# GLA chain: PE transposes of keys and gated outputs moved to DMA crossbar transposes, with new SBUF staging buffers

A Trainium2 kernel in raw Bass for eight cores, reviewed for correctness before it was run.

## The reference

~~~python
import jax, jax.numpy as jnp
from jax import lax
import numpy as np
D_MODEL = 2048
BATCH = 8
SEQ = 2048
DEPTH = 1
HEAD_DIM = 64
N_Q_HEADS = D_MODEL // HEAD_DIM
N_KV_HEADS = 4
GQA_GROUP = N_Q_HEADS // N_KV_HEADS
WINDOW = 128
GLA_HEADS = 4
GLA_DK = (D_MODEL // 2) // GLA_HEADS
GLA_DV = D_MODEL // GLA_HEADS
GLA_GATE_RANK = 16
GLA_GATE_NORMALIZER = 16.0
GLA_CHUNK = 64
FFN_HIDDEN = ((8 * D_MODEL // 3 + 255) // 256) * 256
RMS_EPS = 1e-6
MASK_VALUE = -1e30
IN_WIDTHS = (
    N_Q_HEADS * HEAD_DIM,
    N_KV_HEADS * HEAD_DIM,
    N_KV_HEADS * HEAD_DIM,
    GLA_HEADS * GLA_DK,
    GLA_HEADS * GLA_DK,
    GLA_HEADS * GLA_DV,
    GLA_GATE_RANK,
    GLA_HEADS * GLA_DV,
    D_MODEL,
    D_MODEL,
)
D_IN = sum(IN_WIDTHS)
kernel_name = "hybrid_swa_sink_gla_swiglu_block"
def _rmsnorm(x, w):
    xf = x.astype(jnp.float32)
    y = xf * lax.rsqrt(jnp.mean(xf * xf, axis=-1, keepdims=True) + RMS_EPS)
    return (y * w.astype(jnp.float32)).astype(x.dtype)
def _split_offsets():
    offs, acc = [], 0
    for w in IN_WIDTHS[:-1]:
        acc += w
        offs.append(acc)
    return offs
def _swa_sink_attention(q, k, v, sinks):
    B, T = q.shape[0], q.shape[1]
    nb = T // WINDOW
    qb = q.reshape(B, nb, WINDOW, N_KV_HEADS, GQA_GROUP, HEAD_DIM)
    kb = k.reshape(B, nb, WINDOW, N_KV_HEADS, HEAD_DIM)
    vb = v.reshape(B, nb, WINDOW, N_KV_HEADS, HEAD_DIM)
    k_prev = jnp.concatenate([jnp.zeros_like(kb[:, :1]), kb[:, :-1]], axis=1)
    v_prev = jnp.concatenate([jnp.zeros_like(vb[:, :1]), vb[:, :-1]], axis=1)
    kk = jnp.concatenate([k_prev, kb], axis=2)
    vv = jnp.concatenate([v_prev, vb], axis=2)
    s = jnp.einsum('bnqhgd,bnkhd->bhgnqk', qb, kk).astype(jnp.float32) * (HEAD_DIM ** -0.5)
    qi = jnp.arange(WINDOW)[:, None]
    ki = jnp.arange(2 * WINDOW)[None, :]
    rel = qi + WINDOW - ki
    band = (rel >= 0) & (rel < WINDOW)
    blk = jnp.arange(nb)[:, None, None]
    mask = band[None] & ((blk > 0) | (ki[None] >= WINDOW))
    s = jnp.where(mask, s, MASK_VALUE)
    sink = sinks.astype(jnp.float32).reshape(N_KV_HEADS, GQA_GROUP)[None, :, :, None, None, None]
    sink = jnp.broadcast_to(sink, s.shape[:-1] + (1,))
    p = jax.nn.softmax(jnp.concatenate([s, sink], axis=-1), axis=-1)[..., :-1]
    o = jnp.einsum('bhgnqk,bnkhd->bnqhgd', p.astype(vv.dtype), vv)
    return o.reshape(B, T, N_Q_HEADS * HEAD_DIM)
def _gla(q, k, v, log_a):
    B, T = q.shape[0], q.shape[1]
    nc = T // GLA_CHUNK
    def chunk(t, d):
        return t.astype(jnp.float32).reshape(B, nc, GLA_CHUNK, GLA_HEADS, d).transpose(0, 3, 1, 2, 4)
    qc = chunk(q, GLA_DK) * (GLA_DK ** -0.5)
    kc = chunk(k, GLA_DK)
    vc = chunk(v, GLA_DV)
    g = jnp.cumsum(chunk(log_a, GLA_DK), axis=3)
    g_last = g[..., -1:, :]
    q_dec = qc * jnp.exp(g)
    k_inv = kc * jnp.exp(-g)
    k_to_end = kc * jnp.exp(g_last - g)
    causal = jnp.tril(jnp.ones((GLA_CHUNK, GLA_CHUNK), dtype=bool))
    att = jnp.where(causal, jnp.einsum('bhnid,bhnjd->bhnij', q_dec, k_inv), 0.0)
    o_intra = jnp.einsum('bhnij,bhnjv->bhniv', att, vc)
    upd = jnp.einsum('bhnjd,bhnjv->bhndv', k_to_end, vc)
    decay = jnp.exp(g_last[..., 0, :])
    def step(state, inp):
        d_c, u_c = inp
        return d_c[..., None] * state + u_c, state
    s0 = jnp.zeros((B, GLA_HEADS, GLA_DK, GLA_DV), jnp.float32)
    _, s_prev = lax.scan(step, s0, (jnp.moveaxis(decay, 2, 0), jnp.moveaxis(upd, 2, 0)))
    s_prev = jnp.moveaxis(s_prev, 0, 2)
    o_inter = jnp.einsum('bhnid,bhndv->bhniv', q_dec, s_prev)
    o = o_intra + o_inter
    return o.transpose(0, 2, 3, 1, 4).reshape(B, T, GLA_HEADS, GLA_DV)
def setup_inputs(seed: int = 0) -> dict:
    key = jax.random.key(seed)
    ks = jax.random.split(key, 14)
    f32 = jnp.float32
    def normal(k, shape, scale):
        return jax.random.normal(k, shape, f32) * scale
    return {
        "x": jax.random.normal(ks[0], (BATCH, SEQ, D_MODEL), f32),
        "norm1_w": 1.0 + normal(ks[1], (DEPTH, D_MODEL), 0.02),
        "w_in": normal(ks[2], (DEPTH, D_MODEL, D_IN), D_MODEL ** -0.5),
        "gla_gate_w2": normal(ks[3], (DEPTH, GLA_GATE_RANK, GLA_HEADS * GLA_DK), GLA_GATE_RANK ** -0.5),
        "gla_gate_b": normal(ks[4], (DEPTH, GLA_HEADS * GLA_DK), 0.02),
        "attn_sinks": normal(ks[5], (DEPTH, N_Q_HEADS), 0.5),
        "gla_norm_w": 1.0 + normal(ks[6], (DEPTH, GLA_DV), 0.02),
        "w_out": normal(ks[7], (DEPTH, D_MODEL, D_MODEL), D_MODEL ** -0.5),
        "norm2_w": 1.0 + normal(ks[8], (DEPTH, D_MODEL), 0.02),
        "w_ffn_gate": normal(ks[9], (DEPTH, D_MODEL, FFN_HIDDEN), D_MODEL ** -0.5),
        "w_ffn_up": normal(ks[10], (DEPTH, D_MODEL, FFN_HIDDEN), D_MODEL ** -0.5),
        "w_ffn_down": normal(ks[11], (DEPTH, FFN_HIDDEN, D_MODEL), FFN_HIDDEN ** -0.5),
        "final_norm_w": 1.0 + normal(ks[12], (D_MODEL,), 0.02),
    }
def reference(x, norm1_w, w_in, gla_gate_w2, gla_gate_b, attn_sinks, gla_norm_w, w_out,
              norm2_w, w_ffn_gate, w_ffn_up, w_ffn_down, final_norm_w):
    B, T, _ = x.shape
    offs = _split_offsets()
    h = x
    for l in range(DEPTH):
        u = _rmsnorm(h, norm1_w[l])
        proj = u @ w_in[l]
        aq, ak, av, gq, gk, gv, g_lr, g_r, gate_a, gate_b = jnp.split(proj, offs, axis=-1)
        attn_o = _swa_sink_attention(aq, ak, av, attn_sinks[l])
        gate_logit = (g_lr @ gla_gate_w2[l] + gla_gate_b[l]).astype(jnp.float32)
        log_a = jax.nn.log_sigmoid(gate_logit) / GLA_GATE_NORMALIZER
        gla_o = _gla(gq.reshape(B, T, GLA_HEADS, GLA_DK),
                     gk.reshape(B, T, GLA_HEADS, GLA_DK),
                     gv.reshape(B, T, GLA_HEADS, GLA_DV),
                     log_a.reshape(B, T, GLA_HEADS, GLA_DK))
        gla_o = _rmsnorm(gla_o, gla_norm_w[l]).astype(x.dtype)
        gla_o = gla_o.reshape(B, T, GLA_HEADS * GLA_DV) * jax.nn.silu(g_r)
        merged = jax.nn.sigmoid(gate_a) * attn_o + jax.nn.sigmoid(gate_b) * gla_o
        h = h + merged @ w_out[l]
        v2 = _rmsnorm(h, norm2_w[l])
        ff = jax.nn.silu(v2 @ w_ffn_gate[l]) * (v2 @ w_ffn_up[l])
        h = h + ff @ w_ffn_down[l]
    return _rmsnorm(h, final_norm_w)
~~~

## The kernel before

This version passed the check below.

Parts that the change does not touch are left out, as marked.

~~~python
import numpy as np
import concourse.bass as bass
import concourse.mybir as mybir
from collections import deque
from concourse.bass_utils import run_bass_kernel_spmd
F32 = mybir.dt.float32
BF16 = mybir.dt.bfloat16
AF = mybir.ActivationFunctionType
ALU = mybir.AluOpType
D = 2048
T = 2048
HT = 1024
NTL = HT // 128
KC = D // 128
FF = 5632
HC = FF // 128
DIN = 12816
O_AQ, O_AK, O_AV, O_GQ, O_GK, O_GV, O_GLR, O_GR, O_GA, O_GB = (
    0, 2048, 2304, 2560, 3584, 4608, 6656, 6672, 8720, 10768)
EPS = 1e-6
NEG = -30000.0
KB = 1024
CELL = 256
RING = 4
PIECES = (15, 15, 14)
ENGS = ("pe", "act", "dve", "pool", "sp")
class Op:
    __slots__ = ("eng", "fn", "deps", "chan", "inc", "signal", "count", "is_dma", "seq")
class Sched:
    def __init__(self, nc):
# ... lines 31 to 35 left out
        self.final_waits = []
    def op(self, eng, fn, reads=(), writes=(), dma=False, chan=None):
        o = Op()
        o.eng = eng
# ... lines 40 to 45 left out
        best = {}
        def add(d):
            if (not d.is_dma) and (not dma) and d.eng == eng and eng == "pe":
                return
# ... lines 50 to 81 left out
    def emit(self):
# ... lines 83 to 92 left out
        for chan, ops in self.chan_ops.items():
# ... lines 94 to 100 left out
            if any_sig:
                sems[chan] = nc.alloc_semaphore(name="sm%d" % nsem)
# ... lines 103 to 107 left out
        with nc.Block() as block:
            for e in ENGS:
# ... lines 110 to 113 left out
                def body(engine, stream=stream, fin=fin):
                    known = {}
                    for o in stream:
                        for d in o.deps:
                            if known.get(d.chan, 0) >= d.count:
                                continue
                            engine.wait_ge(sems[d.chan], d.count)
                            known[d.chan] = d.count
                        ins = o.fn(engine)
                        if o.signal:
                            ins.then_inc(sems[o.chan], o.inc)
                    for d in fin:
                        if known.get(d.chan, 0) >= d.count:
                            continue
                        engine.wait_ge(sems[d.chan], d.count)
                        known[d.chan] = d.count
                block_fn = {"pe": block.tensor, "act": block.scalar, "dve": block.vector, "pool": block.gpsimd,
                            "sp": block.sync}[e]
                block_fn(body)
class Buf:
    def __init__(self, nc, name, base, off, shape, dt):
# ... lines 135 to 150 left out
        self.end = off + n * self.es
    def k(self, r0=0, r1=None, c0=0, c1=None):
        r1 = self.rows if r1 is None else r1
        c1 = self.w if c1 is None else c1
        out = []
        for r in range(r0, r1):
# ... lines 157 to 167 left out
def build_nc():
    nc = bass.Bass("TRN2", target_bir_lowering=False)
    S = Sched(nc)
    def din(name, shape):
        return nc.dram_tensor(name, list(shape), F32, kind="ExternalInput").ap()
# ... lines 173 to 187 left out
    out = nc.dram_tensor("out", [T, D], F32, kind="ExternalOutput").ap()
    hd = nc.dram_tensor("hd", [T, D], F32, kind="Internal").ap()
    w2d = nc.dram_tensor("w2d", [96, 1024], BF16, kind="Internal").ap()
    sd = nc.dram_tensor("sd", [4, 128, 1024], F32, kind="Internal").ap()
# ... lines 192 to 196 left out
    TOTAL = 212736
    base = (nc.sbuf_base + 63) // 64 * 64
    cur = [0]
    seen = {}
    def alloc(name, shape, dt, at=None):
        seen[name] = seen.get(name, 0) + 1
        nm = "%s%d" % (name, seen[name])
        if at is None:
            at = cur[0]
            b = Buf(nc, nm, base, at, shape, dt)
# ... lines 207 to 210 left out
        return b
    identb = alloc("identb", [128], BF16)
    nw = alloc("nw", [2, KC], F32, at=256)
    sink = alloc("sink", [32], F32, at=384)
# ... lines 215 to 226 left out
    X = alloc("X", [KC, HT], BF16)
    mT = alloc("mT", [KC, HT], BF16)
    M0 = cur[0]
    MSZ = TOTAL - M0
    assert MSZ >= 75 * KB + 512, MSZ
    ffT = alloc("ffT", [HC, HT], BF16, at=mT.off)
    yX = alloc("yX", [4, D], F32, at=X.off)
    W0 = M0 + 56 * KB
    assert ffT.end <= W0
    c = M0
    kT = [alloc("kT", [HT], BF16, at=M0 + o_ * KB) for o_ in (44, 46, 36, 38)]
    vT = alloc("vT", [NTL, 256], BF16, at=c + 8 * KB)
    a_sel = alloc("a_sel", [8, 128], F32, at=c + 12 * KB)
    a_P = [alloc("a_P", [8, 128], BF16, at=c + (16 + 2 * j) * KB) for j in range(2)]
    a_q = [alloc("a_q", [4, 512], BF16, at=M0 + 40 * KB), alloc("a_q", [4, 512], BF16, at=c + 20 * KB)]
    a_sg = [alloc("a_sg", [4, 512], BF16, at=c + 32 * KB), alloc("a_sg", [4, 512], BF16, at=c + 24 * KB)]
    a_tmp = [alloc("a_tmp", [512], F32, at=c + (28 + 2 * j) * KB) for j in range(2)]
    a_pc = alloc("a_pc", [8, 128], BF16, at=c)
    a_pp = alloc("a_pp", [8, 128], BF16, at=c + 2 * KB)
    a_sm = [alloc("a_sm", [2, 8], F32, at=c + 4 * KB + 256 * j) for j in range(4)]
    a_sd = [alloc("a_sd", [5, 8], F32, at=c + 5 * KB + 256 * j) for j in range(4)]
    nsink = alloc("nsink", [32], F32, at=c + 6 * KB)
    Sst = [alloc("Sst", [2, 512], F32, at=c + 4 * KB * j) for j in range(2)]
    Sbf = [alloc("Sbf", [2, 512], BF16, at=c + 8 * KB + 2 * KB * j) for j in range(2)]
    g_v = [alloc("g_v", [512], BF16, at=c + (12 + j) * KB) for j in range(4)]
    g_rs = [alloc("g_rs", [512], BF16, at=c + (16 + j) * KB) for j in range(4)]
    g_tmp = [alloc("g_tmp", [512], F32, at=c + (20 + 2 * j) * KB) for j in range(2)]
    g_S2 = [alloc("g_S2", [512], F32, at=c + (24 + 2 * j) * KB) for j in range(2)]
    g_G = [alloc("g_G", [512], BF16, at=c + (28 + j) * KB) for j in range(2)]
    g_ktok = [alloc("g_ktok", [256], BF16, at=c + 30 * KB + 512 * j) for j in range(2)]
    g_attm = [alloc("g_attm", [128], BF16, at=c + 31 * KB + 256 * j) for j in range(2)]
    g_sc = [alloc("g_sc", [3, 2, 8], F32, at=M0 + 75 * KB + 256 * j) for j in range(2)]
    qd = alloc("qd", [2, HT], BF16, at=M0 + 40 * KB)
    ki = alloc("ki", [2, HT], BF16, at=M0 + 44 * KB)
    eg = alloc("eg", [2, 512], F32, at=M0 + 48 * KB)
    ei = alloc("ei", [2, 512], F32, at=M0 + 52 * KB)
    gm_ = alloc("gm_", [2, 512], F32, at=M0 + 56 * KB)
    gl_ = alloc("gl_", [2, 512], F32, at=M0 + 60 * KB)
    w2S = alloc("w2S", [HT], BF16, at=M0 + 64 * KB)
    glrS = alloc("glrS", [HT], BF16, at=M0 + 66 * KB)
    gst = [alloc("gst", [96], BF16, at=M0 + 68 * KB + 256 * j) for j in range(2)]
    gr = [alloc("gr", [2, 64], F32, at=M0 + 69 * KB + 512 * j) for j in range(2)]
    wt = [alloc("wt", [HT], F32, at=M0 + 48 * KB + 4 * KB * j) for j in range(2)]
    wp = [alloc("wp", [HT], BF16, at=M0 + 56 * KB + 2 * KB * j) for j in range(3)]
    gnws = alloc("gnws", [512], F32, at=M0 + 72 * KB)
    scanm = alloc("scanm", [512], BF16, at=M0 + 74 * KB)
    hboff = [48, 52, 32, 36, 40, 44, 24, 28]
    hb = [alloc("hb", [D], BF16, at=M0 + o_ * KB) for o_ in hboff]
    hsl = [alloc("hsl", [512], F32, at=W0 + 3 * KB + 2 * KB * j) for j in range(4)]
    hw = [alloc("hw", [512], F32, at=W0 + 3 * KB + 2 * KB * j) for j in range(8)]
    silu = [alloc("silu", [512], BF16, at=W0 + KB * j) for j in range(3)]
    xnr = [alloc("xnr", [D], BF16, at=W0 + 11 * KB + 4 * KB * j) for j in range(2)]
    fnw_sb = alloc("fnw_sb", [D], F32, at=W0 + 11 * KB)
    xn0 = [alloc("xn0", [D], BF16, at=M0 + 4 * KB * j) for j in range(9)]
    ps = [nc.alloc_psum_tensor("ps%d" % i, [128, 512], F32) for i in range(3)]
    psS = nc.alloc_psum_tensor("psS", [128, 4, 512], F32)
    ps += [psS[:, i, :] for i in range(4)]
    ps.append(nc.alloc_psum_tensor("ps7", [128, 512], F32))
    pools = {"m": [0, 1, 2], "s": [3, 4, 5, 6, 7]}
    pix = {"m": 0, "s": 0}
    def bank(p):
        lst = pools[p]
        b = lst[pix[p] % len(lst)]
        pix[p] += 1
        return b
    def trview(b):
        return ps[b][:, 0:256].bitcast(BF16).rearrange("p (a b) -> p a b", a=4)
    stc = [0]
# ... lines 295 to 299 left out
    WQ = {"issued": 0, "used": 0}
    def wkeys(slot, part, nparts):
        return [("w", slot, q) for q in range(4) if q % nparts == part]
    def issue_load():
# ... lines 304 to 308 left out
        for p, (dst_fn, src) in enumerate(parts):
            S.op("pool", (lambda e, dst_fn=dst_fn, src=src, slot=slot: e.dma_start(out=dst_fn(wsl[slot].ap), in_=src)),
                 writes=wkeys(slot, p, len(parts)), dma=True, chan=("w", slot, p))
        WQ["issued"] = i + 1
    def take():
# ... lines 314 to 318 left out
    def wres(slot):
        return [("w", slot, q) for q in range(4)]
    def mm(mms, reads, writes):
        def fn(e):
            ins = None
            for (o_, l_, r_, s0, s1) in mms:
                ins = e.matmul(o_, lhsT=l_, rhs=r_, start=s0, stop=s1)
            return ins
        return S.op("pe", fn, reads=reads, writes=writes)
    def act(out_ap, in_ap, func, reads, writes, **kw):
        S.op("act", lambda e: e.activation(out=out_ap, in_=in_ap, func=func, **kw), reads=reads, writes=writes)
    def tt(eng, out_ap, a, b, op, reads, writes):
        S.op(eng, lambda e: e.tensor_tensor(out=out_ap, in0=a, in1=b, op=op), reads=reads, writes=writes)
    def stt(out_ap, a, sc, b, op0, op1, reads, writes):
        S.op("dve", lambda e: e.scalar_tensor_tensor(out=out_ap, in0=a, scalar=sc, in1=b, op0=op0, op1=op1),
             reads=reads, writes=writes)
    def ts(eng, out_ap, a, s1, s2, op0, op1, reads, writes):
        if s2 is None:
            S.op(eng, lambda e: e.tensor_scalar(out=out_ap, in0=a, scalar1=s1, scalar2=None, op0=op0), reads=reads,
                 writes=writes)
        else:
            S.op(eng, lambda e: e.tensor_scalar(out=out_ap, in0=a, scalar1=s1, scalar2=s2, op0=op0, op1=op1),
                 reads=reads, writes=writes)
    def copy(eng, out_ap, in_ap, reads, writes):
        if eng == "act":
            S.op("act", lambda e: e.copy(out=out_ap, in_=in_ap), reads=reads, writes=writes)
        else:
            S.op(eng, lambda e: e.tensor_copy(out=out_ap, in_=in_ap), reads=reads, writes=writes)
    def memset(eng, ap, v, writes):
        S.op(eng, lambda e: e.memset(ap, v), writes=writes)
    def spdma(out_ap, in_ap, reads, writes, chan):
        return S.op("sp", lambda e: e.dma_start(out=out_ap, in_=in_ap), reads=reads, writes=writes, dma=True, chan=chan)
    def rstd_pool(ss_ap, ss_k, n, f=1.0):
        t_ap, t_k = scol()
        ts("pool", t_ap, ss_ap, f / n, f * EPS, ALU.mult, ALU.add, ss_k, t_k)
        r_ap, r_k = scol()
        tt("pool", r_ap, t_ap, pconst.ap[:, 0:1], ALU.pow, t_k + ["pconst"], r_k)
        return r_ap, r_k
    chain_q = deque()
    side_q = deque()
    def step(q):
        while q:
            try:
                next(q[0])
# ... lines 363 to 374 left out
    def drain_par():
        while par:
            for gen in list(par):
                try:
# ... lines 379 to 388 left out
    def drain(q):
        while q:
            for _ in q.popleft():
                pass
    cst_tmp = alloc("cst_tmp", [4, 128], F32, at=W0)
    S.op("sp", lambda e: e.dma_start(out=nw.ap[:, 0, :], in_=n1), writes=["nw"], dma=True, chan="c0")
    S.op("sp", lambda e: e.dma_start(out=cst_tmp.ap, in_=cst), writes=cst_tmp.all, dma=True, chan="c2")
    S.op("sp", lambda e: e.dma_start(out=nw.ap[:, 1, :], in_=n2), writes=["nw2"], dma=True, chan="c1")
    S.op("sp", lambda e: e.dma_start(out=sink.ap, in_=sink_l), writes=["sink"], dma=True, chan="c3")
# ... lines 398 to 429 left out
    XTB = [sum([xk(t) for t in range(tb * 4, tb * 4 + 4)], []) for tb in range(2)]
    def transposes(src, src_k, t, nwi, qs=(0, 1, 2, 3)):
        for q in qs:
            b = bank("s")
            tv = trview(b)
            def tr(e, q=q, tv=tv):
                ins = None
                for j in range(4):
# ... lines 438 to 498 left out
    def kv_stage(half, tb, vslot, slot):
# ... lines 500 to 515 left out
        for kp in range(2):
            def evk(b, kp=kp):
                for a in range(2):
                    for dst in range(2):
                        kk = kp * 2 + a
                        copy("act" if dst else "dve",
                             kT[kk].ap[dst * 64:dst * 64 + 64, tb * 512:(tb + 1) * 512],
                             ps[b][a * 64:a * 64 + 64, :], [("ps", b)], kT[kk].f(tb * 512, (tb + 1) * 512))
            grp_feat(slot, kp * 128, 128, tb, evk)
            tick()
    def proj_unit(u, slots, half):
# ... lines 527 to 529 left out
        for pr in range(4):
            def evq(b, pr=pr):
                copy("act", aq.ap[:, pr, :], ps[b][:, :], [("ps", b)], aq.k(pr, pr + 1))
            grp_feat(slots[0], pr * 128, 128, tb, evq)
            if pr == 3 and tb == 1:
                issue_load()
            tick()
        for pr in range(4):
            def evg(b, pr=pr):
                tmp = a_tmp[pr % 2]
                act(tmp.ap, ps[b][:, :], AF.Tanh, [("ps", b)], tmp.all, scale=0.5)
                ts("pool", asg.ap[:, pr, :], tmp.ap, 0.5, 0.5, ALU.mult, ALU.add, tmp.all, asg.k(pr, pr + 1))
            grp_feat(slots[1], pr * 128, 128, tb, evg)
            if pr == 3 and tb == 1:
# ... lines 544 to 551 left out
    SB = [("ps", 3 + i) for i in range(4)]
    sview = psS[:, :, :].rearrange("p b (c k) -> p (b c) k", c=2)
    def att_blocks(half):
        blocks = [(kvh, tb, n) for kvh in range(4) for tb in range(2) for n in range(4)]
        def scores(i):
# ... lines 557 to 562 left out
            for pr in range(4):
                for hf in range(2):
# ... lines 565 to 568 left out
                    if gb > 0:
                        l.append((o[:, c0:c0 + 256], q, kT[kvh].ap[hs, (gb - 1) * 128:(gb + 1) * 128], True, True))
                    else:
                        if not first:
                            l.append((o[:, c0:c0 + 128], q, kprev.ap[hs, kvh, :], True, True))
                        l.append((o[:, c0 + 128:c0 + 256], q, kT[kvh].ap[hs, 0:128], True, True))
            if gb > 0:
                rd += kT[kvh].f((gb - 1) * 128, (gb + 1) * 128)
            else:
                rd += kT[kvh].f(0, 128) + kprev.all
            mm(l, rd, SB)
            if first:
                S.op("act", lambda e: e.activation(out=a_sel.ap, in_=sview[:, :, 128:256], func=AF.Copy, scale=0.0,
# ... lines 582 to 592 left out
            sd_ = a_sd[i % 4]
            tt("dve", sd_.ap[:, 0, :], sink.ap[:, kvh * 8:(kvh + 1) * 8], sm.ap[:, 1, :], ALU.add, ["sink"] + sm.all,
               sd_.all)
        def exps(i):
            sm, sd_ = a_sm[i % 4], a_sd[i % 4]
            P = a_P[i % 2]
# ... lines 599 to 602 left out
        def sums(i):
            sd_, P = a_sd[i % 4], a_P[i % 2]
            S.op("dve", lambda e: e.tensor_reduce(out=sd_.ap[:, 2, :], in_=P.ap, axis=mybir.AxisListType.X,
                                                  op=ALU.add), reads=P.all, writes=sd_.all)
            tt("dve", sd_.ap[:, 3, :], sd_.ap[:, 2, :], sd_.ap[:, 1, :], ALU.add, sd_.all, sd_.all)
            S.op("dve", lambda e: e.reciprocal(out=sd_.ap[:, 4, :], in_=sd_.ap[:, 3, :]), reads=sd_.all,
                 writes=sd_.all)
            tt("pool", P.ap, P.ap, sd_.ap[:, 4, :].unsqueeze(2).to_broadcast([128, 8, 128]), ALU.mult, P.all + sd_.all,
               P.all)
        tp = ps[7][:, :].bitcast(BF16).rearrange("p (a b) -> p a b", a=8)
        def trans(i):
            kvh, tb, n = blocks[i]
            P = a_P[i % 2]
            def tr(e):
                ins = None
                for h in range(8):
                    ins = e.transpose(out=tp[:, h, :], in_=P.ap[:, h, :], identity=identb.ap)
                return ins
            S.op("pe", tr, reads=P.all + ["identb"], writes=[("ps", 7)])
            tt("dve", a_pc.ap, tp, tri.ap.unsqueeze(1).to_broadcast([128, 8, 128]), ALU.mult, [("ps", 7), "tri"],
               a_pc.all)
            if half * NTL + tb * 4 + n > 0:
                tt("dve", a_pp.ap, tp, trip.ap.unsqueeze(1).to_broadcast([128, 8, 128]), ALU.mult,
                   [("ps", 7), "trip"], a_pp.all)
        def pv(i):
            kvh, tb, n = blocks[i]
            gb = tb * 4 + n
            kbs = ([(gb - 1, a_pp)] if half * NTL + gb > 0 else []) + [(gb, a_pc)]
            l, rd = [], []
            for j, (blk, pt) in enumerate(kbs):
                va, vk = vap(kvh, blk)
                rd += vk + pt.all
                for hf in range(2):
                    l.append((ps[7][hf * 64:hf * 64 + 64, :], va, pt.ap[:, hf * 4:hf * 4 + 4, :], j == 0,
                              j == len(kbs) - 1))
            mm(l, rd, [("ps", 7)])
            t_ = gb * 128
            asg = a_sg[tb]
            tt("dve", mT.ap[:, kvh * 4:(kvh + 1) * 4, t_:t_ + 128], ps[7][:, :].rearrange("p (a b) -> p a b", a=4),
               asg.ap[:, :, n * 128:(n + 1) * 128], ALU.mult, [("ps", 7)] + asg.k(0, 4, n * 128, (n + 1) * 128),
               mT.k(kvh * 4, kvh * 4 + 4, t_, t_ + 128))
        N = len(blocks)
        for i in range(N + 2):
            if 0 <= i - 2:
                trans(i - 2)
            if 0 <= i - 1 < N:
                sums(i - 1)
            if i < N:
                scores(i)
            yield
            if i < N:
                exps(i)
            if 0 <= i - 2:
                pv(i - 2)
            yield
    gbank = ["s"]
    def gates_pre(h, tb):
        for dk in range(2):
            b = bank(gbank[0])
            mm([(ps[b][:, :], w2S.ap[0:96, h * 256 + dk * 128:h * 256 + (dk + 1) * 128],
                 glrS.ap[0:96, tb * 512:(tb + 1) * 512], True, True)], w2S.all + glrS.f(tb * 512, (tb + 1) * 512),
               [("ps", b)])
            bc = gbias.ap[:, h * 2 + dk:h * 2 + dk + 1]
            ts("dve", gm_.ap[:, dk, :], ps[b][:, :], bc, 0.0, ALU.add, ALU.min, [("ps", b), "gbias"],
               gm_.k(dk, dk + 1))
            act(gl_.ap[:, dk, :], ps[b][:, :], AF.Abs, [("ps", b), "gbias"], gl_.k(dk, dk + 1), bias=bc)
            yield
        act(gl_.flat, gl_.flat, AF.Exp, gl_.all, gl_.all, scale=-1.0)
        act(gl_.flat, gl_.flat, AF.Ln, gl_.all, gl_.all, bias=1.0)
        yield
        tt("dve", gm_.flat, gm_.flat, gl_.flat, ALU.subtract, gm_.all + gl_.all, gm_.all)
        for dk in range(2):
            S.op("dve", lambda e, dk=dk: e.tensor_tensor_scan(out=gl_.ap[:, dk, :], data0=scanm.ap,
                                                              data1=gm_.ap[:, dk, :], initial=0.0, op0=ALU.mult,
                                                              op1=ALU.add),
                 reads=scanm.all + gm_.k(dk, dk + 1), writes=gl_.k(dk, dk + 1))
        yield
        gv = gl_.flat.rearrange("p (a b) -> p a b", a=8)
        mid = gv[:, :, 63:64].to_broadcast([128, 8, 128])
        tt("dve", gm_.flat.rearrange("p (a b) -> p a b", a=8), gv, mid, ALU.subtract, gl_.all, gm_.all)
        yield
    def gates_fin(h, tb):
        sc = g_sc[h % 2]
        act(eg.flat, gm_.flat, AF.Exp, gm_.all, eg.all, scale=1.0 / 16)
# ... lines 687 to 697 left out
    def s_init(half, h):
        st_ = Sst[h % 2]
        if half == 0:
            memset("pool", st_.flat, 0.0, st_.all)
        else:
            spdma(st_.flat, sd[h], [("sd", h)], st_.all, ("sl", h % 2))
    def chain_pair(half, h, t0):
        st_, sb_ = Sst[h % 2], Sbf[h % 2]
        sc = g_sc[h % 2]
        def c1(t):
            tb = t // 4
            cs = slice(t * 128, (t + 1) * 128)
            qk = qd.k(0, 2, t * 128, (t + 1) * 128)
            kk = ki.k(0, 2, t * 128, (t + 1) * 128)
            if half * NTL + t > 0:
                for dk in range(2):
                    act(sb_.ap[:, dk, :], st_.ap[:, dk, :], AF.Copy, st_.k(dk, dk + 1) + [("gsc", h % 2, 2, tb)],
                        sb_.k(dk, dk + 1), scale=sc.ap[:, 2, dk, t:t + 1])
            for dk in range(2):
                s2 = g_S2[dk]
                ts("pool", s2.ap, st_.ap[:, dk, :], sc.ap[:, 0, dk, t:t + 1], None, ALU.mult, None,
                   st_.k(dk, dk + 1) + [("gsc", h % 2, 0, tb)], s2.all)
            b = bank("s")
            mm([(ps[b][:, 0:128], ki.ap[:, dk, cs], qd.ap[:, dk, cs], dk == 0, dk == 1) for dk in range(2)], qk + kk,
               [("ps", b)])
            am = g_attm[t % 2]
            tt("dve", am.ap, ps[b][:, 0:128], tri.ap, ALU.mult, [("ps", b), "tri"], am.all)
            b2 = bank("s")
            tv = trview(b2)
            def tr(e):
                ins = None
                for dk in range(2):
                    ins = e.transpose(out=tv[:, dk, :], in_=ki.ap[:, dk, cs], identity=identb.ap)
                return ins
            S.op("pe", tr, reads=kk + ["identb"], writes=[("ps", b2)])
            kt = g_ktok[t % 2]
            copy("act", kt.ap, tv[:, 0:2, :].rearrange("p a b -> p (a b)"), [("ps", b2)], kt.all)
        def c2(t):
            tb = t // 4
            cs = slice(t * 128, (t + 1) * 128)
            am, kt, v = g_attm[t % 2], g_ktok[t % 2], g_v[t % 4]
            bo = bank("s")
            first = half * NTL + t == 0
            l = [(ps[bo][:, :], am.ap, v.ap, True, first)]
            rd = am.all + v.all
            if not first:
                for dk in range(2):
                    l.append((ps[bo][:, :], qd.ap[:, dk, cs], sb_.ap[:, dk, :], False, dk == 1))
                rd = rd + qd.k(0, 2, t * 128, (t + 1) * 128) + sb_.all
            mm(l, rd, [("ps", bo)])
            G = g_G[t % 2]
            ss, ssk = scol()
            S.op("act", lambda e: e.activation(out=G.ap, in_=ps[bo][:, :], func=AF.Square, accum_out=ss),
                 reads=[("ps", bo)], writes=G.all + ssk)
            r, rk = rstd_pool(ss, ssk, 512, 16.0)
            bus = []
            for dk in range(2):
                bu = bank("s")
                bus.append(bu)
                mm([(ps[bu][:, :], kt.ap[:, dk * 128:(dk + 1) * 128], v.ap, True, True)], kt.all + v.all, [("ps", bu)])
                s2 = g_S2[dk]
                stt(st_.ap[:, dk, :], ps[bu][:, :], sc.ap[:, 1, dk, t:t + 1], s2.ap, ALU.mult, ALU.add,
                    [("ps", bu), ("gsc", h % 2, 1, tb)] + s2.all, st_.k(dk, dk + 1))
            rs = g_rs[t % 4]
            stt(G.ap, ps[bo][:, :], r, rs.ap, ALU.mult, ALU.mult, [("ps", bo)] + rk + rs.all, G.all)
        def c3(t):
            G = g_G[t % 2]
            b = bank("s")
            tv = trview(b)
            def tr(e):
                ins = None
                for j in range(4):
                    ins = e.transpose(out=tv[:, j, :], in_=G.ap[:, j * 128:(j + 1) * 128], identity=identb.ap)
                return ins
            S.op("pe", tr, reads=G.all + ["identb"], writes=[("ps", b)])
            mk_ = mT.k(h * 4, h * 4 + 4, t * 128, (t + 1) * 128)
            mv = mT.ap[:, h * 4:(h + 1) * 4, t * 128:(t + 1) * 128]
            tt("dve", mv, tv, mv, ALU.add, [("ps", b)] + mk_, mk_)
        a, b_ = t0, t0 + 1
        c1(a)
        yield
        c2(a)
        yield
        c1(b_)
        yield
        c2(b_)
        yield
        c3(a)
        yield
        c3(b_)
        if t0 == NTL - 2 and half == 0 and h < 3:
            spdma(sd[h], st_.flat, st_.all, [("sd", h)], ("ss", h % 2))
        yield
    def gla_head(half, h):
        slot = take()
        for tb in range(2):
            for dk in range(2):
                def evq(b, dk=dk, tb=tb):
                    stt(qd.ap[:, dk, tb * 512:(tb + 1) * 512], ps[b][:, :], 1.0 / 16, eg.ap[:, dk, :], ALU.mult,
                        ALU.mult, [("ps", b)] + eg.k(dk, dk + 1), qd.k(dk, dk + 1, tb * 512, (tb + 1) * 512))
                grp_feat(slot, dk * 128, 128, tb, evq)
                tick()
            for dk in range(2):
                def evk(b, dk=dk, tb=tb):
                    tt("dve", ki.ap[:, dk, tb * 512:(tb + 1) * 512], ps[b][:, :], ei.ap[:, dk, :], ALU.mult,
                       [("ps", b)] + ei.k(dk, dk + 1), ki.k(dk, dk + 1, tb * 512, (tb + 1) * 512))
                grp_feat(slot, 256 + dk * 128, 128, tb, evk)
                if tb == 1 and dk == 1:
                    issue_load()
                tick()
            if tb == 0:
                gates_fin(h, 1)
        def settle():
            drain(chain_q)
            gbank[0] = "s"
            if h == 0 and half == 0:
                copy("pool", vprev.ap, vT.ap[:, NTL - 1, :].rearrange("p (a b) -> p a b", a=4), vT.k(NTL - 1, NTL),
                     vprev.all)
            if h + 1 < 4:
                side_q.append(gates_side(h + 1))
            s_init(half, h)
        if h > 0:
            settle()
        sv, sr, sb2 = take(), take(), take()
        for p in range(4):
            if p > 0:
                chain_q.append(chain_pair(half, h, 2 * p - 2))
            for t in (2 * p, 2 * p + 1):
                def evv(b, t=t):
                    copy("act", g_v[t % 4].ap, ps[b][:, :], [("ps", b)], g_v[t % 4].all)
                grp_tok(sv, 0, 512, t, evv)
                if t == NTL - 1:
                    issue_load()
                tick()
                if h == 0 and t == 1:
                    settle()
            for t in (2 * p, 2 * p + 1):
                def evr(b, t=t):
                    tmp = g_tmp[t % 2]
                    rs = g_rs[t % 4]
                    act(tmp.ap, ps[b][:, :], AF.Tanh, [("ps", b)], tmp.all, scale=0.5)
                    stt(rs.ap, tmp.ap, 1.0, ps[b][:, :], ALU.add, ALU.mult, tmp.all + [("ps", b)], rs.all)
                grp_tok(sr, 0, 512, t, evr)
                if t == NTL - 1:
                    issue_load()
                tick()
            for t in (2 * p, 2 * p + 1):
                def evb(b, t=t):
                    tmp = g_tmp[t % 2]
                    rs = g_rs[t % 4]
                    act(tmp.ap, ps[b][:, :], AF.Tanh, [("ps", b)], tmp.all, scale=0.5)
                    stt(rs.ap, tmp.ap, 1.0, rs.ap, ALU.add, ALU.mult, tmp.all + rs.all, rs.all)
                    tt("pool", rs.ap, rs.ap, gnws.ap, ALU.mult, rs.all + gnws.all, rs.all)
                grp_tok(sb2, 0, 512, t, evb)
                if t == NTL - 1:
                    issue_load()
                tick()
            drain(chain_q)
        drain(side_q)
        chain_q.append(chain_pair(half, h, NTL - 2))
    def hview(half, t, g):
        r0 = half * HT + t * 128
        return hd[r0:r0 + 128, g * 512:(g + 1) * 512]
    def norm2_tile(t):
        s_, sk_ = scol()
        S.op("dve", lambda e: e.tensor_reduce(out=s_, in_=ssb.ap[:, t * 4:t * 4 + 4], axis=mybir.AxisListType.X,
                                              op=ALU.add),
             reads=[("ss", t, g) for g in range(4)], writes=sk_)
        r, rk = rstd_pool(s_, sk_, D)
        yield
        ts("dve", hb[t].ap, hb[t].ap, r, None, ALU.mult, None, hb[t].all + rk, hb[t].all)
        yield
        transposes(hb[t].ap, hb[t].all, t, 1, (0, 1))
        yield
        transposes(hb[t].ap, hb[t].all, t, 1, (2, 3))
        yield
    def wout_stage(half):
        seq = [(g, t) for g in range(4) for t in range(NTL)]
        slots = {}
        def xload(i):
            if i >= len(seq):
                return
            g, t = seq[i]
            r0 = half * HT + t * 128
            spdma(hw[i % 8].ap, x[r0:r0 + 128, g * 512:(g + 1) * 512], [], hw[i % 8].all, ("hl", i % 8))
        def hstore(i):
            if i < 0:
                return
            g, t = seq[i]
            spdma(hview(half, t, g), hw[i % 8].ap, hw[i % 8].all, [("h", half, t, g)], ("hs", i % 8))
        for i in range(6):
            xload(i)
        slot = None
        for i, (g, t) in enumerate(seq):
            if t == 0:
                slot = take()
            if g == 0 and t == 6:
                drain(chain_q)
            b = bank("m")
            mm([(ps[b][:, :], mT.ap[:, k, t * 128:(t + 1) * 128], wsl[slot].ap[:, k, :], k == 0, k == KC - 1)
                for k in range(KC)], wres(slot) + mT.k(0, KC, t * 128, (t + 1) * 128), [("ps", b)])
            if t == NTL - 1:
                issue_load()
            if i >= 2:
                xload(i + 4)
            hs = hw[i % 8]
            tt("dve", hs.ap, ps[b][:, :], hs.ap, ALU.add, [("ps", b)] + hs.all, hs.all)
            hstore(i - 1)
            hk = hb[t].f(g * 512, (g + 1) * 512)
            ssc = ssb.ap[:, t * 4 + g:t * 4 + g + 1]
            S.op("act", lambda e, hs=hs, t=t, g=g, ssc=ssc: e.activation(
                out=hb[t].ap[:, g * 512:(g + 1) * 512], in_=hs.ap, func=AF.Square, accum_out=ssc),
                reads=hs.all, writes=hk + [("ss", t, g)])
            copy("act", hb[t].ap[:, g * 512:(g + 1) * 512], hs.ap, hs.all, hk)
            tick()
            if g == 3:
                par.append(norm2_tile(t))
        hstore(len(seq) - 1)
        if half == 0:
            spdma(sd[3], Sst[1].flat, Sst[1].all, [("sd", 3)], ("ss", 1))
    def ffn_gu(half):
        n = [0]
        sls = [take(), take()]
        order = [(j, sub, 0) for j in range(2) for sub in range(2)]
        order += [(j, sub, 1) for j in range(2) for sub in range(2)]
        order += [(j, sub, tb) for j in range(2, HC // 2) for sub in range(2) for tb in range(2)]
        for j, sub, tb in order:
            if (j, sub, tb) == (0, 0, 1):
                drain_par()
            if (j, sub, tb) == (2, 0, 0) and half == 1:
                load_fnw()
                for t in range(NTL):
                    side_q.append(final_tile(t))
            if (sub, tb) == (0, 0) and j >= 2:
                sls.append(take())
            slot = sls[j]
            hc = j * 2 + sub
            bg = bank("m")
            mm([(ps[bg][:, :], wsl[slot].ap[:, k, sub * 128:(sub + 1) * 128],
                 X.ap[:, k, tb * 512:(tb + 1) * 512], k == 0, k == KC - 1) for k in range(KC)],
               wres(slot) + XTB[tb], [("ps", bg)])
# ... lines 939 to 941 left out
            tick()
            bu = bank("m")
            mm([(ps[bu][:, :], wsl[slot].ap[:, k, 256 + sub * 128:256 + (sub + 1) * 128],
                 X.ap[:, k, tb * 512:(tb + 1) * 512], k == 0, k == KC - 1) for k in range(KC)],
               wres(slot) + XTB[tb], [("ps", bu)])
            tt("dve", ffT.ap[:, hc, tb * 512:(tb + 1) * 512], ps[bu][:, :], sl.ap, ALU.mult,
               [("ps", bu)] + sl.all, ffT.k(hc, hc + 1, tb * 512, (tb + 1) * 512))
            if (sub, tb) == (1, 1):
                issue_load()
            tick()
    out_dmas = []
    def final_rstd(half, t):
        s_, sk_ = scol()
        S.op("dve", lambda e: e.tensor_reduce(out=s_, in_=ssb.ap[:, 32 + t * 4:32 + t * 4 + 4],
                                              axis=mybir.AxisListType.X, op=ALU.add),
             reads=[("ssy", t, g) for g in range(4)], writes=sk_)
        return rstd_pool(s_, sk_, D)
    def final_stt(dst, dk_, r, rk, g):
        stt(dst, dst, r, fnw_sb.ap[:, g * 512:(g + 1) * 512], ALU.mult, ALU.mult,
            dk_ + rk + fnw_sb.f(g * 512, (g + 1) * 512), dk_)
    def final_store(half, t, g, src, sk_, chan):
        r0 = half * HT + t * 128
        out_dmas.append(spdma(out[r0:r0 + 128, g * 512:(g + 1) * 512], src, sk_, [("out", half, t, g)], chan))
    def final_tile(t):
        r, rk = final_rstd(0, t)
# ... lines 967 to 1001 left out
    def down_evac(half, t, g, b, j):
# ... lines 1003 to 1007 left out
        else:
            dst, dk_ = hs.ap, hs.all
        tt("dve", dst, ps[b][:, :], hs.ap, ALU.add, [("ps", b)] + hs.all, dk_)
        jk = silu[t % 3]
        ssc = ssb.ap[:, 32 + t * 4 + g:32 + t * 4 + g + 1]
# ... lines 1013 to 1016 left out
    def norm1_one(t):
# ... lines 1018 to 1026 left out
        for _ in sleep(2):
            yield
        ts("dve", buf.ap, buf.ap, r, None, ALU.mult, None, buf.all + rk, buf.all)
        for _ in sleep(2):
            yield
# ... lines 1032 to 1166 left out
def make_in_maps(inputs, ncores=8):
# ... lines 1168 to 1173 left out
    shared = {
# ... lines 1175 to 1184 left out
        "w2r": np.ascontiguousarray(np.tile(f(inputs["gla_gate_w2"])[0], (6, 1))),
# ... lines 1186 to 1201 left out
~~~

## The change

The change takes the two transposes of the gated-linear-attention chain off TensorE, PSUM and the evacuation copies, and issues them as DMA crossbar transposes from the SP queue. Keys are transposed once per head, 512 tokens at a time, into a resident `g_ktok` right after `ki` is evacuated. The gated output `G` is transposed into a double-buffered `g_GT`. The second tile's `c3` is put off through `late`/`flush()` so that the transfer's latency is covered by the next pair's work.

~~~diff
--- before.py
+++ after.py
@@ -252,9 +252,10 @@
     g_rs = [alloc("g_rs", [512], BF16, at=c + (16 + j) * KB) for j in range(4)]
     g_tmp = [alloc("g_tmp", [512], F32, at=c + (20 + 2 * j) * KB) for j in range(2)]
     g_S2 = [alloc("g_S2", [512], F32, at=c + (24 + 2 * j) * KB) for j in range(2)]
     g_G = [alloc("g_G", [512], BF16, at=c + (28 + j) * KB) for j in range(2)]
-    g_ktok = [alloc("g_ktok", [256], BF16, at=c + 30 * KB + 512 * j) for j in range(2)]
+    g_ktok = alloc("g_ktok", [NTL, 256], BF16, at=c + 32 * KB)
+    g_GT = [alloc("g_GT", [4, 128], BF16, at=c + (36 + j) * KB) for j in range(2)]
     g_attm = [alloc("g_attm", [128], BF16, at=c + 31 * KB + 256 * j) for j in range(2)]
     g_sc = [alloc("g_sc", [3, 2, 8], F32, at=M0 + 75 * KB + 256 * j) for j in range(2)]
     qd = alloc("qd", [2, HT], BF16, at=M0 + 40 * KB)
     ki = alloc("ki", [2, HT], BF16, at=M0 + 44 * KB)
@@ -655,8 +656,15 @@
             if 0 <= i - 2:
                 pv(i - 2)
             yield
     gbank = ["s"]
+    late = []
+    def flush():
+        while late:
+            late.pop(0)()
+    def xbar(out_ap, in_ap, reads, writes, chan):
+        S.op("sp", lambda e: e.dma_start_transpose(out=out_ap, in_=in_ap), reads=reads, writes=writes, dma=True,
+             chan=("xb",) + chan)
     def gates_pre(h, tb):
         for dk in range(2):
             b = bank(gbank[0])
             mm([(ps[b][:, :], w2S.ap[0:96, h * 256 + dk * 128:h * 256 + (dk + 1) * 128],
@@ -721,22 +729,12 @@
             mm([(ps[b][:, 0:128], ki.ap[:, dk, cs], qd.ap[:, dk, cs], dk == 0, dk == 1) for dk in range(2)], qk + kk,
                [("ps", b)])
             am = g_attm[t % 2]
             tt("dve", am.ap, ps[b][:, 0:128], tri.ap, ALU.mult, [("ps", b), "tri"], am.all)
-            b2 = bank("s")
-            tv = trview(b2)
-            def tr(e):
-                ins = None
-                for dk in range(2):
-                    ins = e.transpose(out=tv[:, dk, :], in_=ki.ap[:, dk, cs], identity=identb.ap)
-                return ins
-            S.op("pe", tr, reads=kk + ["identb"], writes=[("ps", b2)])
-            kt = g_ktok[t % 2]
-            copy("act", kt.ap, tv[:, 0:2, :].rearrange("p a b -> p (a b)"), [("ps", b2)], kt.all)
         def c2(t):
             tb = t // 4
             cs = slice(t * 128, (t + 1) * 128)
-            am, kt, v = g_attm[t % 2], g_ktok[t % 2], g_v[t % 4]
+            am, v = g_attm[t % 2], g_v[t % 4]
             bo = bank("s")
             first = half * NTL + t == 0
             l = [(ps[bo][:, :], am.ap, v.ap, True, first)]
             rd = am.all + v.all
@@ -753,29 +751,24 @@
             bus = []
             for dk in range(2):
                 bu = bank("s")
                 bus.append(bu)
-                mm([(ps[bu][:, :], kt.ap[:, dk * 128:(dk + 1) * 128], v.ap, True, True)], kt.all + v.all, [("ps", bu)])
+                mm([(ps[bu][:, :], g_ktok.ap[:, t, dk * 128:(dk + 1) * 128], v.ap, True, True)],
+                   g_ktok.k(t, t + 1, dk * 128, (dk + 1) * 128) + v.all, [("ps", bu)])
                 s2 = g_S2[dk]
                 stt(st_.ap[:, dk, :], ps[bu][:, :], sc.ap[:, 1, dk, t:t + 1], s2.ap, ALU.mult, ALU.add,
                     [("ps", bu), ("gsc", h % 2, 1, tb)] + s2.all, st_.k(dk, dk + 1))
             rs = g_rs[t % 4]
             stt(G.ap, ps[bo][:, :], r, rs.ap, ALU.mult, ALU.mult, [("ps", bo)] + rk + rs.all, G.all)
+            xbar(g_GT[t % 2].ap, G.ap, G.all, g_GT[t % 2].all, ("G", t % 2))
         def c3(t):
-            G = g_G[t % 2]
-            b = bank("s")
-            tv = trview(b)
-            def tr(e):
-                ins = None
-                for j in range(4):
-                    ins = e.transpose(out=tv[:, j, :], in_=G.ap[:, j * 128:(j + 1) * 128], identity=identb.ap)
-                return ins
-            S.op("pe", tr, reads=G.all + ["identb"], writes=[("ps", b)])
+            gt = g_GT[t % 2]
             mk_ = mT.k(h * 4, h * 4 + 4, t * 128, (t + 1) * 128)
             mv = mT.ap[:, h * 4:(h + 1) * 4, t * 128:(t + 1) * 128]
-            tt("dve", mv, tv, mv, ALU.add, [("ps", b)] + mk_, mk_)
+            tt("dve", mv, gt.ap, mv, ALU.add, gt.all + mk_, mk_)
         a, b_ = t0, t0 + 1
         c1(a)
+        flush()
         yield
         c2(a)
         yield
         c1(b_)
@@ -783,9 +776,9 @@
         c2(b_)
         yield
         c3(a)
         yield
-        c3(b_)
+        late.append(lambda: c3(b_))
         if t0 == NTL - 2 and half == 0 and h < 3:
             spdma(sd[h], st_.flat, st_.all, [("sd", h)], ("ss", h % 2))
         yield
     def gla_head(half, h):
@@ -801,8 +794,11 @@
                 def evk(b, dk=dk, tb=tb):
                     tt("dve", ki.ap[:, dk, tb * 512:(tb + 1) * 512], ps[b][:, :], ei.ap[:, dk, :], ALU.mult,
                        [("ps", b)] + ei.k(dk, dk + 1), ki.k(dk, dk + 1, tb * 512, (tb + 1) * 512))
                 grp_feat(slot, 256 + dk * 128, 128, tb, evk)
+                xbar(g_ktok.ap[:, tb * 4:tb * 4 + 4, dk * 128:(dk + 1) * 128], ki.ap[:, dk, tb * 512:(tb + 1) * 512],
+                     ki.k(dk, dk + 1, tb * 512, (tb + 1) * 512),
+                     g_ktok.k(tb * 4, tb * 4 + 4, dk * 128, (dk + 1) * 128), ("k", tb, dk))
                 if tb == 1 and dk == 1:
                     issue_load()
                 tick()
             if tb == 0:
@@ -892,8 +888,9 @@
             if t == 0:
                 slot = take()
             if g == 0 and t == 6:
                 drain(chain_q)
+                flush()
             b = bank("m")
             mm([(ps[b][:, :], mT.ap[:, k, t * 128:(t + 1) * 128], wsl[slot].ap[:, k, :], k == 0, k == KC - 1)
                 for k in range(KC)], wres(slot) + mT.k(0, KC, t * 128, (t + 1) * 128), [("ps", b)])
             if t == NTL - 1:
~~~

## The check

The check is the build for the chip, then a run in the instruction-level simulator with its race detector on. The run must end, and the outputs must be finite and agree with the reference within bounds. The ways it can end:

A. it passes
B. a data race: two accesses to the same memory (SBUF, PSUM or DRAM) that nothing orders, a PSUM bank conflict among them
C. a semaphore race: a wait that different increments can meet, or an increment or clear that is not ordered with a wait and can change what the wait sees
D. deadlock or hang: instructions wait on each other for ever, whether the build finds the cycle, the simulator stops, or the run times out
E. NaN or inf turns up in an output or on the way
F. wrong values: finite, but they differ from the reference by more than the check allows
G. a read of memory that was never written or still holds another tile's data, or an access out of bounds
H. the build refuses the kernel: no space, an operand or instruction that the hardware rules do not allow, or a check of the builder such as low-precision accumulation
I. the chip stops the program with an error

## The review, before the run

**Layouts.** Both transposes intend out[p, j, c] = in[c, j*128 + p]. For keys this gives `g_ktok[token, tile, dk*128 + d]`, which is the lhsT slice that c2 uses. For G it gives the four feature blocks that c3 adds into `mT`. The dtype is bf16, there are 128 partitions, and source and destination lie in SBUF. The Trainium skill's "DMA: Bandwidth & Descriptors" wants 2-byte data, HWDGE issue and an SBUF destination, and SP satisfies that. The remaining build risk is whether the builder accepts a 3-D, strided output.

**Transpose streams.** Every crossbar transpose goes through SP and the visible pool loads are plain, so two transpose streams do not meet.

**Semaphores.** `("xb","G",t%2)` and `("xb","k",tb,dk)` each guard one buffer region. The next DMA on a channel rewrites that region, so it waits for the readers, which waited for the previous DMA. Six more semaphores are added. Every dependency points backwards in trace order, so no cycle arises.

**`late`.** `flush()` runs after the next pair's c1(a), or at wout g=0, t=6. `mT` tile 7 is read at t=7, and `g_GT[1]` is next written in the following c2(b). This is safe.

**`g_ktok` across heads.** The old head's last pair takes four ticks to reach c2(7). The tb=0 transposes write tiles 0..3, and the tb=1 transposes write tiles 4..7 after those four ticks. This is safe.

**PSUM.** c1 uses one bank fewer. In c2, `bo` and two `bu` fit the five-bank rotation.

**New addresses.** `g_ktok` takes M0+32..36 KB and `g_GT` takes 36..38 KB. The visible GLA buffers left this range free, but others alias it, among them `a_sg[0]` (32..36), `kT[2]` (36..38), `hb[2]` (32..36) and `hb[3]` (36..40). The scheduler orders aliased accesses in trace order, so an overlap does not race. It silently delivers the last value traced. What matters is whether a foreign write is traced between producer and consumer.

**`hb[3]` against `g_GT[0]`: the least trusted place.** `chain_pair(half, 3, 6)` is queued at the end of the last head and advances one yield per wout tick. The existing aliasing fits that pace: `hb[4]` over `qd` is written at t=4, just after c2(7) at t=3's tick.
- The t=0 tick runs c1(6).
- The t=1 tick runs c2(6), which transposes into `g_GT[0]` at 36..37 KB.
- The t=2 tick runs c1(7).
- At t=3, before its tick, `out=hb[t].ap[:, g * 512:(g + 1) * 512]` with g=0 writes `hb[3]` bytes 0..1024, which are 36..37 KB. The act copy then writes the same bytes.
- The t=4 tick runs c3(6), whose `tt("dve", mv, gt.ap, mv, ALU.add, ...)` reads `g_GT[0]`.

So c3(6) adds residual-stream values of tile 3 in place of the transposed G. The drain and flush at t=6 come too late. In both halves, 512 of 2048 merged features for 128 tokens gain finite errors of order 1. Through `w_out` that is roughly 0.5 per element in those rows, far above bf16 noise.

`hb[2]` at g=0 covers only `g_ktok` tiles 0 and 1, which are dead by then. `g_GT[1]` meets `hb[3]` only at g=1.

**`a_sg[0]` against `g_ktok`.** Attention trails the projections by one unit plus two blocks, judging by `settle()` and the `a_q`/`a_sg` reuse. On that count pv(27) (kvh=3, tb=0, n=3) is traced at the fourth tick of `gla_head(half, 0)`. The tb=0, dk=1 transpose is traced before that tick. It overwrites bytes 768..1024 and 1792..2048 of `a_sg[0]`, the n=3 gates of two head pairs. Those gates become key values, again finite.

**Uninitialised reads and numerics.** Both new buffers are fully written before use. A bf16 transpose is exact.

The driver and `tick()` are not shown, but one step per tick is what makes the old aliasing correct.

Chances: A 6%, B 4%, C 2%, D 2%, E 1%, F 71%, G 2%, H 11%, I 1%.

Forecast: F.

## The result

The version read memory that it had not written, or went out of bounds.

~~~text
RuntimeError: Attempt to read data for sbuf tensor g_GT1_108 (id: 71) accessed memory that's potentially conflicting with
  - hb4_136 (line 143, 
~~~

## The repair

A later version passed the same check. Against the failing version:

~~~diff
--- before.py
+++ after.py
@@ -247,20 +247,19 @@
     a_sd = [alloc("a_sd", [5, 8], F32, at=c + 5 * KB + 256 * j) for j in range(4)]
     nsink = alloc("nsink", [32], F32, at=c + 6 * KB)
     Sst = [alloc("Sst", [2, 512], F32, at=c + 4 * KB * j) for j in range(2)]
     Sbf = [alloc("Sbf", [2, 512], BF16, at=c + 8 * KB + 2 * KB * j) for j in range(2)]
     g_v = [alloc("g_v", [512], BF16, at=c + (12 + j) * KB) for j in range(4)]
     g_rs = [alloc("g_rs", [512], BF16, at=c + (16 + j) * KB) for j in range(4)]
     g_tmp = [alloc("g_tmp", [512], F32, at=c + (20 + 2 * j) * KB) for j in range(2)]
     g_S2 = [alloc("g_S2", [512], F32, at=c + (24 + 2 * j) * KB) for j in range(2)]
     g_G = [alloc("g_G", [512], BF16, at=c + (28 + j) * KB) for j in range(2)]
-    g_ktok = alloc("g_ktok", [NTL, 256], BF16, at=c + 32 * KB)
-    g_GT = [alloc("g_GT", [4, 128], BF16, at=c + (36 + j) * KB) for j in range(2)]
+    g_ktok = alloc("g_ktok", [NTL, 256], BF16, at=c + 68 * KB)
     g_attm = [alloc("g_attm", [128], BF16, at=c + 31 * KB + 256 * j) for j in range(2)]
     g_sc = [alloc("g_sc", [3, 2, 8], F32, at=M0 + 75 * KB + 256 * j) for j in range(2)]
     qd = alloc("qd", [2, HT], BF16, at=M0 + 40 * KB)
     ki = alloc("ki", [2, HT], BF16, at=M0 + 44 * KB)
     eg = alloc("eg", [2, 512], F32, at=M0 + 48 * KB)
     ei = alloc("ei", [2, 512], F32, at=M0 + 52 * KB)
     gm_ = alloc("gm_", [2, 512], F32, at=M0 + 56 * KB)
     gl_ = alloc("gl_", [2, 512], F32, at=M0 + 60 * KB)
     w2S = alloc("w2S", [HT], BF16, at=M0 + 64 * KB)
@@ -753,24 +752,24 @@
                 bu = bank("s")
                 bus.append(bu)
                 mm([(ps[bu][:, :], g_ktok.ap[:, t, dk * 128:(dk + 1) * 128], v.ap, True, True)],
                    g_ktok.k(t, t + 1, dk * 128, (dk + 1) * 128) + v.all, [("ps", bu)])
                 s2 = g_S2[dk]
                 stt(st_.ap[:, dk, :], ps[bu][:, :], sc.ap[:, 1, dk, t:t + 1], s2.ap, ALU.mult, ALU.add,
                     [("ps", bu), ("gsc", h % 2, 1, tb)] + s2.all, st_.k(dk, dk + 1))
             rs = g_rs[t % 4]
             stt(G.ap, ps[bo][:, :], r, rs.ap, ALU.mult, ALU.mult, [("ps", bo)] + rk + rs.all, G.all)
-            xbar(g_GT[t % 2].ap, G.ap, G.all, g_GT[t % 2].all, ("G", t % 2))
+            xbar(rs.ap.rearrange("p (a b) -> p a b", a=4), G.ap, G.all, rs.all, ("G", t % 4))
         def c3(t):
-            gt = g_GT[t % 2]
+            gt = g_rs[t % 4]
             mk_ = mT.k(h * 4, h * 4 + 4, t * 128, (t + 1) * 128)
             mv = mT.ap[:, h * 4:(h + 1) * 4, t * 128:(t + 1) * 128]
-            tt("dve", mv, gt.ap, mv, ALU.add, gt.all + mk_, mk_)
+            tt("dve", mv, gt.ap.rearrange("p (a b) -> p a b", a=4), mv, ALU.add, gt.all + mk_, mk_)
         a, b_ = t0, t0 + 1
         c1(a)
         flush()
         yield
         c2(a)
         yield
         c1(b_)
         yield
         c2(b_)
@@ -889,19 +888,22 @@
                 slot = take()
             if g == 0 and t == 6:
                 drain(chain_q)
                 flush()
             b = bank("m")
             mm([(ps[b][:, :], mT.ap[:, k, t * 128:(t + 1) * 128], wsl[slot].ap[:, k, :], k == 0, k == KC - 1)
                 for k in range(KC)], wres(slot) + mT.k(0, KC, t * 128, (t + 1) * 128), [("ps", b)])
             if t == NTL - 1:
                 issue_load()
-            if i >= 2:
+            if i == 4:
+                for q in (6, 7, 8):
+                    xload(q)
+            elif i > 4:
                 xload(i + 4)
             hs = hw[i % 8]
             tt("dve", hs.ap, ps[b][:, :], hs.ap, ALU.add, [("ps", b)] + hs.all, hs.all)
             hstore(i - 1)
             hk = hb[t].f(g * 512, (g + 1) * 512)
             ssc = ssb.ap[:, t * 4 + g:t * 4 + g + 1]
             S.op("act", lambda e, hs=hs, t=t, g=g, ssc=ssc: e.activation(
                 out=hb[t].ap[:, g * 512:(g + 1) * 512], in_=hs.ap, func=AF.Square, accum_out=ssc),
                 reads=hs.all, writes=hk + [("ss", t, g)])
~~~

## Which parts matter

Each of these was run through the same check:

- only the part of the repair at lines 762 to 767 (from `xbar(g_GT[t % 2].ap, G.ap, G.all, g_GT[t % 2].all, ("G", t % 2))`) of the failing version: passed the check
- only the part of the repair at lines 898 to 898 (from `if i >= 2:`) of the failing version: read memory that it had not written, or went out of bounds, as before

## Why

The fault is an address that two buffers use at the same time. The change added `g_GT = [alloc("g_GT", [4, 128], BF16, at=c + (36 + j) * KB) for j in range(2)]` with `c = M0`, so `g_GT[0]` covers M0+36 KB to M0+37 KB. `hboff = [48, 52, 32, 36, 40, 44, 24, 28]` puts `hb[3]` at M0+36 KB as well.

`alloc` names buffers with `nm = "%s%d" % (name, seen[name])`, counting from 1. The message's `g_GT1` is therefore `g_GT[0]`, and `hb4` is `hb[3]`, which is exactly this overlapping pair.

The order of events follows from the last chain pair of head 3. `gla_head` ends with `chain_q.append(chain_pair(half, h, NTL - 2))`, so tiles 6 and 7 are left to run inside `wout_stage`. `tick()` is not printed; the count below takes one chain step per tick, with none between the two stages.

- The tick of trip i=0 runs c1(6).
- The tick of i=1 runs c2(6), which issues `xbar(g_GT[t % 2].ap, ...)` into `g_GT[0]`.
- The tick of i=2 runs c1(7).
- Trip i=3 has g=0, t=3. Before its tick, the Square activation and then `copy("act", hb[t].ap[:, g * 512:(g + 1) * 512], hs.ap, hs.all, hk)` write 512 bf16 values, 1 KB, at the start of `hb[3]`. That is all of `g_GT[0]`. The tick then runs c2(7).
- The tick of i=4 runs c3(6), whose `tt("dve", mv, gt.ap, mv, ALU.add, gt.all + mk_, mk_)` reads `g_GT[0]`.

The bytes now belong to `hb[3]`, so the simulator refuses the read. The `drain(chain_q)` and the new `flush()` at t=6 come after the damage.

Before the change, c3 read G from `g_G`, at 28 to 30 KB. That lies under `hb[7]`, which is first written at t=7, after the drain. The move to 36 KB put c3's input under a buffer that is first written three trips before the drain.

The part of the repair at the c2 and c3 lines removes the fault, and alone it passed the check. It transposes G into `g_rs[t % 4]`, whose gate values were last needed by the `stt` into `G.ap` just before. `g_rs` lies at 16 to 20 KB, outside the 24 to 56 KB that the `hb` buffers cover. The transposed G therefore survives until c3 reads it. This is a cure, not a silenced check.

The `xload` part alone failed as before, so it does not touch this fault. It belongs with moving `g_ktok` to 68 KB. There tiles 6 and 7 occupy 71 to 72 KB, under `hw[6]` at 71 to 73 KB (`W0` is M0+56 KB). In the failing version `xload(6)` is issued at i=2, before c2(7) reads tile 7 in the tick of i=3. The repair delays it to i=4. The move without that delay was not run.

The `g_ktok` move was not needed either. The passing partial run leaves `g_ktok` at 32 KB and keeps the unused `g_GT` allocation. There, `hb[2]` at g=0 covers only tiles 0 and 1, which are no longer read.

Not settled: the message is cut off and gives neither the half nor the trip. The evidence fixes the two buffers; the trip numbers rest on the assumed pace of `tick()`.

## On a chip

Yes: on the step count above, c3 would read what ScalarE last wrote into `hb[3]` and add those residual-stream values to `mT` instead of the transposed G, giving wrong but finite outputs. This rests on the code's addresses and order of issue, and on the keys of `Buf`, whose code is printed only in part, ordering accesses to aliased bytes; nothing shown ran on a chip.

## The review in hindsight

The review found the cause and chose another letter. Its section "`hb[3]` against `g_GT[0]`: the least trusted place" names the same two buffers as the tool message and counts the trips.

The step that went wrong is "It silently delivers the last value traced." It assumed that the simulator only moves bytes and that the damage would appear in the comparison with the reference. The check's simulator also follows which tensor owns the bytes. Each `alloc(..., at=...)` makes a separately named tensor, so a read through `g_GT` after a write through `hb` is a read that still holds another tile's data. That is case G, and it comes before any output is compared.

The second suspicion, "`a_sg[0]` against `g_ktok`", was not borne out. The partial run that kept `g_ktok` at 32 KB passed. The review's attention lag was an inference about a driver that is left out.

## What to carry to other kernels

When a buffer is placed by hand in a free-looking address range, list every other buffer at those bytes, those of the next stage included. Then count whether the last reader comes before the first foreign write that follows the buffer's own. Work that one stage leaves queued for the next, as the last chain pair is here, extends a buffer's life past its own stage. Once a foreign write is found between a write and its read, remember that a simulator which tracks ownership can refuse the read, as it did here, before any value is compared.
